# A change to a kernel

A Trainium2 kernel in raw Bass. Each change is traced through the code before it is run; then its result is given, and at the end why.

## The inputs

From the reference program:

~~~python
D_MODEL = 1024
BATCH = 1
SEQ = 1024
DEPTH = 1
DEC_BATCH = 1
DEC_SEQ = 512
PAST_LEN = 128
D_S5 = D_MODEL // 2
S5_GROUP = 16
S5_GROUPS = D_S5 // S5_GROUP
S5_STATE = 64
N_DIR = 2
D_CONV = D_MODEL // 2
CONV_WIDTH = 3
N_MEM = 256
XATTN_HEADS = 4
XATTN_HEAD_DIM = D_MODEL // XATTN_HEADS
D_FF = -(-8 * D_MODEL // (3 * 256)) * 256
N_GATES = 2
D_IN = D_S5 + 3 * D_CONV + N_GATES * D_MODEL
EPS = 1e-6
DT_MIN = 1e-3
DT_MAX = 1e-1
kernel_name = "hybrid_s5_shortconv_memxattn_encoder"
~~~

The reference program's inputs, by name, type and shape:

~~~text
x_prompt: float32 [1, 1024, 1024]
x_sample: float32 [1, 512, 1024]
mem_prompt: float32 [1, 256, 1024]
mem_sample: float32 [1, 256, 1024]
norm_mix_g: float32 [1, 1024]
w_in: float32 [1, 1024, 4096]
b_gate: float32 [1, 2048]
s5_a_re: float32 [1, 2, 32, 64]
s5_a_im: float32 [1, 2, 32, 64]
s5_log_dt: float32 [1, 2, 32]
s5_b_re: float32 [1, 2, 32, 64, 16]
s5_b_im: float32 [1, 2, 32, 64, 16]
s5_c_re: float32 [1, 2, 32, 16, 64]
s5_c_im: float32 [1, 2, 32, 16, 64]
s5_d: float32 [1, 512]
w_glu_a: float32 [1, 512, 1024]
w_glu_b: float32 [1, 512, 1024]
conv_w: float32 [1, 3, 512]
w_conv_out: float32 [1, 512, 1024]
w_o: float32 [1, 1024, 1024]
norm_xattn_g: float32 [1, 1024]
norm_mem_g: float32 [1, 1024]
w_q: float32 [1, 1024, 1024]
w_kv: float32 [1, 1024, 2048]
w_xo: float32 [1, 1024, 1024]
norm_ffn_g: float32 [1, 1024]
w_gate_up: float32 [1, 1024, 5632]
w_down: float32 [1, 2816, 1024]
norm_final_g: float32 [1024]
~~~

## The kernel

This version passes the check below. Parts that the changes do not touch are left out, as marked.

~~~python
import math
import concourse.bass as bass
from concourse import mybir
F32 = mybir.dt.float32
F32R = mybir.dt.float32r
I32 = mybir.dt.int32
ALU = mybir.AluOpType
ACT = mybir.ActivationFunctionType
AX = mybir.AxisListType
P = 128
D = 1024
KT = D // P
T_PROMPT, T_SAMPLE = 1024, 512
T = T_PROMPT + T_SAMPLE
BLK = 512
NB = T // BLK
# ... lines 17 to 19 left out
DH = 512
HT = DH // P
DFF = 2816
FT = DFF // P
EPS = 1e-6
SCALE = HD ** -0.5
GROUPS, GP, NS = 32, 16, 64
GD = 2 * GROUPS
C = 8
NC = T // C
# ... lines 30 to 38 left out
SLOT0, RES0 = {}, {}
# ... lines 40 to 48 left out
G_STEPS = FT
# ... lines 50 to 67 left out
class Count:
# ... lines 69 to 75 left out
    def enter(self, i, each):
        self.base, self.each, self.raised = self.n, each, 0
        self.n = self.base + i * each
    def leave(self, times):
        assert self.raised == self.each, (self.raised, self.each)
        self.n = self.base + times * self.each
def build(nc, io, scratch):
# ... lines 83 to 89 left out
    XN = keep("XN", [2, KT, T], F32R)
# ... lines 91 to 112 left out
    def at(name, kb, shape, dt=F32):
        assert w0 + kb * K + 4 * math.prod(shape) <= nc.sbuf_usable_end, name
        return nc.alloc_sbuf_tensor_at(name, [P] + shape, dt, offset=w0 + int(kb * K))
# ... lines 116 to 126 left out
    PA = at("PA", 88, [16, GD])
    BX, BY, CX, CY, BBX, BBY = (at(n, 36 + 2 * i, [GROUPS, GP]) for i, n in
# ... lines 129 to 141 left out
    H = at("H", 0, [SLOTS, GD])
    U = at("U", 48.5, [GROUPS, NC])
    VT = at("VT", 72.5, [2, 4 * P])
    LL = at("LL", 78.5, [2, 2, LAGS * GP])
    DM = at("DM", 82.5, [GROUPS, GP])
    VN = at("VN", 84.5, [2, 4, P])
    WK = at("WK", 88.5, [2, 4, P])
    BBL = at("BBL", 92.5, [2, 4, GP])
    S1, S2 = at("S1", 91, [2, GD]), at("S2", 92, [2, GD])
    TG = at("TG", 72.5, [2, BLK])
    GS = at("GS", 76.5, [T])
# ... lines 153 to 159 stand in the diff
    SQ2 = at("SQ2", 48, [2, T])
    ACC2 = at("ACC2", 82, [T])
# ... lines 162 to 166 left out
    PB = at("PB", 64, [2, 4, NMEM])
    PT = at("PT", 72, [2, 2, BLK])
# ... lines 169 to 174 stand in the diff
    AF = low("AF", 84, [2, 2, GRP], F32R)
    RINGS = (96, 104, 112, 100, 108, 116)
    EH = [low(f"EH{n}", kb, [BLK], F32R) for n, kb in enumerate(RINGS)]
    EL = [low(f"EL{n}", kb + 2, [BLK], F32R) for n, kb in enumerate(RINGS)]
# ... lines 179 to 198 left out
    PS = [nc.alloc_psum_tensor(f"bank{i}", [P, BLK], F32) for i in range(8)]
    sem = {}
    def S(name):
        if name not in sem:
            sem[name] = nc.alloc_semaphore(name)
        return sem[name]
# ... lines 205 to 208 left out
    res, evac = S("results"), S("evacuated")
    def loop(eng, times):
        return eng.Fori(0, times)
# ... lines 212 to 215 left out
    def blk(b):
        return slice(b * BLK, (b + 1) * BLK)
    def bank(q):
# ... lines 219 to 224 stand in the diff
        return PS[6 + b % 2]
    def gcol(g, b):
# ... lines 227 to 242 left out
    def _(sp):
        def weights(n, parity, i=0):
            if not (isinstance(i, int) and n + 2 * i < 2):
                sp.wait_ge(wlo, n - 1 + 2 * i)
            sp.dma_start(WR[:, parity, :], tile_of(io["W_all"], n + 2 * i)).then_inc(raw[parity], 16)
        weights(0, 0)
        for k in range(0, KT, 2):
            sp.dma_start(MEM[:, k:k + 2, :], io["memT"][:, k:k + 2, :]).then_inc(S(f"mem_in{k // 2}"), 16)
            if k == 0:
                sp.dma_start(gains[:], io["gains"]).then_inc(S("gains_in"), 16)
            if k == 2:
                weights(1, 1)
        for dst, src in ((ones, "ones"), (epsc, "eps"), (sgn, "sgn"), (ident, "ident"),
                         (bgate, "bgate"), (convw, "convw")):
            sp.dma_start(dst[:], io[src]).then_inc(S("consts_in"), 16)
        sp.dma_start(s5d[0:GP, :], io["s5_d"]).then_inc(S("consts_in"), 16)
        weights(2, 0)
        def x_load(k):
            sp.dma_start(XS[k % 4][:], io["xT"][k]).then_inc(S(f"x_in{k % 4}"), 16)
# ... lines 262 to 268 left out
        for j, name in enumerate(("a_re", "a_im", "log_dt")):
            sp.dma_start(PA[:, j, :], io[name]).then_inc(S("params_in"), 16)
# ... lines 271 to 307 left out
        for j in range(4):
            weights(SLOT0["co"] + j + 2, j % 2)
            if j == 0:
                sp.wait_ge(S("cin_lo"), NB * HT)
# ... lines 312 to 314 left out
                for s in range(C):
                    sp.dma_start(U[GP * s:GP * (s + 1)], u_rows[:, s]).then_inc(S("u_in"), 16)
# ... lines 317 to 326 left out
        def s5a(i, last=False):
            for par in range(2):
                it = 2 * i + par
                if not last:
                    sp.wait_ge(S("v_turned"), it + 1)
                    load_v(it + 2, par)
                    sp.wait_ge(S("lags"), it + 1)
                    load_w(it + 2, par)
                sp.wait_ge(S("lags_staged"), it + 1)
# ... lines 336 to 340 left out
        for par in range(2):
            sp.wait_ge(S(f"lags_stored{par}"), 8 * 16)
        for s in range(C):
            sp.dma_start(M_d[GP * s:GP * (s + 1)],
                         L_d[:, :, (C - 1 - s) * GP:(C - 1 - s) * GP + P]).then_inc(S("m_stored"), 16)
# ... lines 346 to 353 left out
        with loop(nc.sync, 8) as i:
            for par in range(2):
                weights(SLOT0["gate"] + par + 2, par, i)
                sp.wait_ge(S("gate_made"), 2 * NB * i + NB * (par + 1))
                sp.dma_start(tile_of(G_d, 2 * i + par), GS[:]).then_inc(S("gate_stored"), 16)
# ... lines 359 to 379 stand in the diff
                sp.wait_ge(S("merged_lo"), NB * (j - 1))
            for dst, src in ((COL, CO_d[j]), (G2L, G_d[KT + j]), (G1L, G_d[j])):
                sp.dma_start(dst[:, b], src).then_inc(S(f"glu_in{b}"), 16)
        glu_loads(0)
        for j in range(KT):
            weights(SLOT0["glu"] + j + 2, j % 2)
# ... lines 386 to 388 left out
        for k in range(2):
            sp.dma_start(XR[:, k, :], io["xT"][k]).then_inc(S(f"xr_in{k}"), 16)
        def wo(i, more_x):
            for par in range(2):
                weights(SLOT0["wo"] + par + 2, par, i)
                if more_x:
                    sp.wait_ge(evac, RES0["wo"] + NB * (par + 1) + 2 * NB * i)
                    sp.dma_start(XR[:, par, :], tile_of(io["xT"], 2 * i + par + 2)).then_inc(S(f"xr_in{par}"), 16)
# ... lines 397 to 414 left out
        for par in range(2):
# ... lines 416 to 424 left out
        for par in range(2):
# ... lines 426 to 444 left out
        def y_store(k, g, c):
            sp.dma_start(io["yT"][k, :, c], HR[:, k, c]).then_inc(S("out_stored"), 16)
# ... lines 447 to 452 left out
        for g in range(2):
# ... lines 454 to 467 left out
            if g == 0:
                raw_load(r + G_RAWS, FFN_W, n + G_ENTRIES - 5)
                raw_load(r + G_RAWS + 1, FFN_W + 1, n + G_ENTRIES - 2)
                for m in range(4, 7):
                    sp.wait_ge(S(f"staged_out{m % 3}"), staged_count(HT - 1, m))
# ... lines 473 to 489 left out
    def _(pool):
        step = Count(S("pool_step"))
        def then(ins):
            step.up(ins)
            pool.wait_ge(step.sem, step.n)
# ... lines 495 to 497 left out
        pool.wait_ge(S("params_made"), 1)
# ... lines 499 to 504 stand in the diff
        step.up(nc.gpsimd.memset(PR[:, 0, :], 1.0))
        then(nc.gpsimd.memset(PI[:, 0, :], 0.0))
        for k in range(1, NPOW):
            tt(T1, PR[:, k - 1, :], AR, ALU.mult)
            tt(T2, PI[:, k - 1, :], AI, ALU.mult)
            tt(PR[:, k, :], T1, T2, ALU.subtract)
# ... lines 511 to 513 left out
        for out, src, n, sign, down in ((PVR, PR, C, 1.0, 0), (PVI, PI, C, plus, 0),
                                        (PWR, PR, NPOW, minus, 1), (PWI, PI, NPOW, -1.0, 1)):
            for d in range(2):
                a = src[:, 0:n, d * GROUPS:(d + 1) * GROUPS]
                then(nc.gpsimd.tensor_scalar(out[:, 0:n, d * GROUPS:(d + 1) * GROUPS],
                                             a[:, ::-1, :] if d == down else a, sign, None, ALU.mult))
        then(nc.gpsimd.tensor_scalar(LR[:], PR[:, C, :], 1.0, None, ALU.mult))
        then(nc.gpsimd.tensor_scalar(LI[:], PI[:, C, :], minus, None, ALU.mult))
        then(nc.gpsimd.tensor_scalar(CIS, CI, plus, None, ALU.mult))
# ... lines 523 to 531 stand in the diff
            tt(bt, BY[:], ci, ALU.mult)
            tt(BBX[:], BX[:], cr, ALU.mult)
            tt(BBX[:], BBX[:], bt, ALU.add)
            tt(bt, BX[:], ci, ALU.mult)
# ... lines 536 to 541 stand in the diff
                    g0 = 8 * i + 4 * par
                    made = 16 * d + 4 * i + 2 * par
                    def powers(a, n):
                        a = a[:, 0:n, bass.ds(d * GROUPS + g0, 4)]
                        return a.rearrange("p k g -> p g k").unsqueeze(3).to_broadcast([P, 4, n, GP])
# ... lines 547 to 550 left out
                    v, w = cut(TB[:, par, :], C), cut(TC[:, par, :], NPOW)
                    pool.wait_ge(S(f"tables_stored{par}"), 32 * (4 * d + i))
                    tt(v, values(BBX, C), powers(PVR, C), ALU.mult)
                    tt(cut(TX, C), values(BBY, C), powers(PVI, C), ALU.mult)
                    nc.gpsimd.tensor_tensor(v, v, cut(TX, C), ALU.add).then_inc(S("tables_made"), 1)
                    pool.wait_ge(S("tables_made"), made + 1)
# ... lines 557 to 562 stand in the diff
                    pool.wait_ge(S("tables_made"), made + 2)
                    pool.dma_start(W_d[:, bass.ds(g0, 4), NPOW * GP * d:NPOW * GP * (d + 1)],
                                   TC[:, par, :].rearrange("p (g c) -> p g c", g=4)
                                   ).then_inc(S(f"tables_stored{par}"), 16)
                step.leave(4)
        with loop(nc.gpsimd, 4) as i:
# ... lines 569 to 585 left out
    def _(pe):
# ... lines 587 to 595 left out
        def dense(q, i, each, par, tiles, ins):
            for r, (cols, b) in enumerate((t, b) for t in tiles for b in range(NB)):
# ... lines 598 to 600 left out
                last.then_inc(res, 1)
        def last_pair(name, norm):
# ... lines 603 to 607 left out
            for k in range(KT):
                for b in range(NB):
# ... lines 610 to 612 left out
                    if k == KT - 1:
                        last.then_inc(res, 1)
# ... lines 615 to 718 left out
        def s5a(i):
            for par in range(2):
                it = 2 * i + par
# ... lines 722 to 725 left out
                if not isinstance(i, int):
                    pe.wait_ge(S("lags_staged"), it - 1)
# ... lines 728 to 737 left out
                pe.wait_ge(S("v_staged"), it + 1)
                if not isinstance(i, int):
                    pe.wait_ge(S("h_fwd"), 2 * (it - 1))
                    pe.wait_ge(S("h_bwd"), 2 * (it - 1))
# ... lines 742 to 759 left out
        pe.wait_ge(evac, RES0["glu"])
        pe.wait_ge(S("scan"), SCAN_STEPS * 5)
        def s5b(i):
            for par in range(2):
                q = 2 * i + par
                pe.wait_ge(S(f"s5b_in{par}"), 32 * (i + 1))
# ... lines 766 to 773 stand in the diff
                        nc.tensor.matmul(o, ML[par][:, g, :], u[:, c0:c0 + n], start=True, stop=False)
                        for d in (1, 0):
                            h = H[:, slot:slot + n, bass.ds(d * GROUPS + QUAD * q + g, 1)].rearrange("p s o -> p (s o)")
                            last = nc.tensor.matmul(o[:, ::-1] if d else o,
                                                    WO[par][:, g, d, :], h, start=False, stop=d == 0)
                    if g % 2:
                        last.then_inc(S("s5_out"), 1)
# ... lines 781 to 787 stand in the diff
        slots("wo", 3, K8, xin, first=1)
        last_pair("wo", 1)
# ... lines 790 to 827 left out
        def xo_part(j, b, ks):
# ... lines 829 to 832 left out
            if k == KT - 1:
                last.then_inc(res, 1)
# ... lines 835 to 871 left out
        def ffn_step(n, p, s, g, first=False, side=False):
            for j, (bk, op) in enumerate(PRODUCTS):
                if side and j == 3:
                    pe.wait_ge(S("side_added"), KT * (g + 1))
                    pe.wait_ge(S("down_added"), 16 * (CHUNKS * g + 2))
                    group_sums(FA)
                pe.wait_ge(S("entry_lo"), n + j + 1)
                if first and g:
                    pe.wait_ge(S(f"xop_in{op}"), 32)
                if first and g == 0:
                    pe.wait_ge(S("x_ready"), j + 1)
                if j == 0 and not (first and g == 0):
                    pe.wait_ge(S("silu"), 2 * s - 1)
                if j == 1 and not (first and g == 0):
                    pe.wait_ge(S("summed"), 5 * s - 3)
                if j == 2:
                    pe.wait_ge(S("first_kept"), s + 1)
                if j == 3:
                    pe.wait_ge(S("summed"), 5 * s + 1)
                if j == 4 and not (first and g == 0):
                    pe.wait_ge(S("summed"), 5 * s)
                if j == 4 and first and g:
                    pe.wait_ge(S("down_added"), 16 * CHUNKS)
                if j == 6:
                    pe.wait_ge(S("summed"), 5 * s + 3)
                fresh = j in (0, 1, 4, 5)
                for a in range(HT):
                    last = product(PS[bk][:, 0:HB], factors((p + j) % RINGF, a), (XH[op][:, a, :], XL[op][:, a, :]),
                                   fresh and a == 0, a == HT - 1, not fresh)
                last.then_inc(S("products"), 1)
# ... lines 902 to 960 left out
    def _(act):
        def copy(out, in_, scale=1.0):
            return nc.scalar.activation(out, in_, ACT.Copy, scale=scale)
        def hi(m, q, i=0, each=0, di=1):
            par = m % 2
            act.wait_ge(raw[par], 16 * (m // 2 + 1) + 16 * di * i)
            act.wait_ge(res, q + each * i)
            copy(WHI[:, par, :], WR[:, par, :]).then_inc(whi, 1)
# ... lines 969 to 972 left out
        def roots(norm):
            for b in range(NB):
                act.wait_ge(S("sums"), NB * norm + b + 1)
                root(RB[:, blk(b)], sums_bank(b)[:]).then_inc(S("root"), 1)
# ... lines 977 to 980 left out
        def x_tile(k):
            act.wait_ge(S(f"x_in{k % 4}"), 16 * (k // 4 + 1))
            copy(XN[:, 0, k, :], XS[k % 4][:], gains[:, 0, k:k + 1]).then_inc(S("x_hi"), 1)
# ... lines 984 to 987 left out
        copy(WHI[:, 0, :], WR[:, 0, :]).then_inc(whi, 1)
        act.wait_ge(S("gains_in"), 16)
        for k in range(KT):
            if k % 2 == 0:
                act.wait_ge(S(f"mem_in{k // 2}"), 16)
            copy(MN[:, 0, k, :], MEM[:, k, :], gains[:, 1, k:k + 1]).then_inc(S("mem_hi"), 1)
        act.wait_ge(raw[1], 16)
        copy(WHI[:, 1, :], WR[:, 1, :]).then_inc(whi, 1)
# ... lines 996 to 1006 left out
        for n in range(3, 2 * KT):
# ... lines 1008 to 1013 stand in the diff
                    root(RB[:, blk(b)], PS[b][:]).then_inc(S("root"), 1)
        def hi_pair(name, i, each, par):
# ... lines 1016 to 1025 stand in the diff
            for jj in range(2):
                j = 2 * i + jj
                for part in range(3):
                    m = 3 * jj + part
                    hi(SLOT0["conv"] + m + 1, RES0["conv"] + NB * m, i, 6 * NB, 3)
                    if part == 1:
# ... lines 1032 to 1035 left out
                    if part == 2:
                        if jj == 1:
                            act.wait_ge(S("tables_made"), 32 * i)
                        for b in range(NB):
# ... lines 1040 to 1042 left out
                            copy(one(CIN, j)[:, 0, blk(b)], TT[:, n % 2, :]).then_inc(S("cin_hi"), 1)
# ... lines 1044 to 1046 left out
        def states_away(it, src, d, signal):
            dst = H[:, :, bass.ds(d * GROUPS + 2 * it, 2)].rearrange("p s g -> p g s")
            src = src[:, 0:2 * NC].rearrange("p (g c) -> p g c", g=2)
            for lo, n, c in ((1, NCP, 0), (SLOT_S + 1, NCS, NCP)):
                copy(dst[:, :, lo:lo + n], src[:, :, c:c + n]).then_inc(signal, 1)
        def s5a(i):
            for par in range(2):
                it = 2 * i + par
                act.wait_ge(S("v_turned"), it + 1)
                if not isinstance(i, int):
                    act.wait_ge(S("states_bwd"), it - 1)
                copy(VT[:, par, :], PS[par][:]).then_inc(S("v_staged"), 1)
                act.wait_ge(S("states_fwd"), it + 1)
# ... lines 1060 to 1065 left out
        def gate(i):
            for par in range(2):
                hi_pair("gate", i, NB, par)
                act.wait_ge(S("gate_stored"), 32 * i + 16 * par)
                copy(bcol[:, par:par + 1], bgate[:, bass.ds(2 * i + par, 1)]).then_inc(S("bias"), 1)
                act.wait_ge(S("bias"), 2 * i + par + 1)
                for b in range(NB):
                    n = NB * par + b
                    act.wait_ge(evac, RES0["gate"] + n + 1 + 2 * NB * i)
                    nc.scalar.activation(GS[:, blk(b)], TG[:, n % 2, :], ACT.Sigmoid, bias=bcol[:, par:par + 1]
                                         ).then_inc(S("gate_made"), 1)
        for par in range(2):
# ... lines 1078 to 1102 stand in the diff
                    j = 2 * i + par
                    hi_pair(name, i, NB, par)
                    act.wait_ge(evac, RES0[name] + NB * (par + 1) + 2 * NB * i)
                    if not isinstance(i, int):
# ... lines 1107 to 1121 left out
        def split_residual(name, norm):
            gain = gains[:, norm + 1, :]
            for k in range(KT):
                if k < KT - 1:
                    act.wait_ge(S("xn_free"), (KT - 1) * (norm - 1) + k + 1)
                else:
                    act.wait_ge(res, RES0[name] + NB * KT)
                    act.wait_ge(evac, RES0[name] + NB * KT)
                copy(XN[:, 0, k, :], HR[:, k, :], gain[:, k:k + 1]).then_inc(S("hn_hi"), 1)
# ... lines 1131 to 1140 left out
        for par in range(2):
# ... lines 1142 to 1152 left out
        for n in range(HEADS * NB):
# ... lines 1154 to 1159 left out
            copy(PT[:, n % 2, 1, :], PS[5][:]).then_inc(S("pt_staged"), 1)
# ... lines 1161 to 1167 left out
        def entry_hi(n, p, src):
            copy(EH[p][:], src).then_inc(S("entry_hi"), 1)
        def next_hi(kind, n, p, s, rg, ru, i):
            if kind in (0, 2):
                act.wait_ge(S(f"raw{rg % RAWS}"), raw_count(rg, i))
            elif kind == 5:
                act.wait_ge(S(f"raw{ru % RAWS}"), raw_count(ru, i))
            else:
                act.wait_ge(S("combined"), 4 * s + {1: 2, 3: 3, 4: 1, 6: 4}[kind])
            entry_hi(n, p, operand(kind, rg, ru))
        def down_hi(m, n, p, rd, i):
            act.wait_ge(S(f"raw{(rd + m // 2) % RAWS}"), raw_count(rd + m // 2, i))
            entry_hi(n, p, down_operand(m, rd))
# ... lines 1181 to 1188 stand in the diff
                if j == 0:
                    if not (isinstance(s, int) and s == 0):
                        act.wait_ge(S("summed"), 5 * s - 3)
                    copy(S1T[:], PS[0][:, 0:HB]).then_inc(S("first_kept"), 1)
                if j == 2:
                    if s == 0:
                        act.wait_ge(S("x_ready"), 5)
                    else:
                        act.wait_ge(S("acts"), 2 * s - 1)
                    nc.scalar.activation(SG1[:], PS[0][:, 0:HB], ACT.Silu).then_inc(S("silu"), 1)
                q = (p + 6 + j) % RINGF
                if j == 0:
                    next_hi(6, n + 6, q, s, rg, ru, i)
                elif follow == "S":
                    next_hi(j - 1, n + 6 + j, q, s + 1, ng, nu, i)
                elif j < 5:
                    down_hi(j - 1, n + 6 + j, q, rd, i)
                elif ng is not None:
                    next_hi(j - 5, n + 6 + j, q, s + 1, ng, nu, i)
                if j in (1, 2) and not fresh:
                    act_hi(s - 1, 1 - odd, j - 1)
                if s == 0 and j < 2:
                    x_hi(T4 + j)
                if side and j in (2, 5):
                    side_square(side[0], side[1] + j // 5)
                if j == 6:
                    act.wait_ge(S("summed"), 5 * s + 5)
                    if not (isinstance(s, int) and s == 0):
                        act.wait_ge(S("acts"), 2 * s)
                    nc.scalar.activation(SG2[:], G2T[:], ACT.Silu).then_inc(S("silu"), 1)
        def down(n, p, s, d, ng, nu, i, side=None, stage=None):
# ... lines 1220 to 1226 left out
        def staged_hi(a, m, f, made):
# ... lines 1228 to 1232 left out
            copy(SH[m % 3][:], SF[f][:]).then_inc(S("staged_hi"), 1)
# ... lines 1234 to 1249 left out
        def side_square(g, k):
            if g and k == 0:
                for m in range(4, 7):
                    act.wait_ge(S(f"staged_out{m % 3}"), staged_count(HT - 1, m))
# ... lines 1254 to 1264 left out
        for j in range(XO_SLOTS):
# ... lines 1266 to 1283 left out
            if j == 15:
                act.wait_ge(res, RES0["ffn"] - 2)
# ... lines 1286 to 1289 left out
        act.wait_ge(res, RES0["ffn"])
# ... lines 1291 to 1293 left out
        for g in range(2):
# ... lines 1295 to 1297 left out
            def pair(i, last=False):
                q = r + 4 + 6 * i
                ffn_step(n + PAIR0 + 18 * i, 2, s + 2 + 2 * i, 0, q, q + 1, "D", q + 2, q + 4, q + 5, 0,
                         side=(g, 2) if i == 0 else None)
                down(n + PAIR0 + 7 + 18 * i, 3, s + 3 + 2 * i, d + i, q + 4, q + 5, 0,
                     side=(g, 4) if i == 0 else None, stage=i - STAGE0 if i >= STAGE0 and g == 0 else None)
                if not last:
                    ffn_step(n + PAIR0 + 11 + 18 * i, 1, s + 3 + 2 * i, 1, q + 4, q + 5, "S", None, q + 6, q + 7, 0,
# ... lines 1306 to 1315 stand in the diff
                    act.wait_ge(S("down_made"), 16 * (d + CHUNKS - 1) + 8 + 2 * m + 2)
                    next_hi(2 + m, n + G_ENTRIES + 2 + m, (2 + m) % RINGF, s + G_STEPS, r + G_RAWS, r + G_RAWS + 1, 0)
# ... lines 1318 to 1321 left out
        for b in range(2):
# ... lines 1323 to 1327 left out
            for k in range(KT - POOL_TILES, KT):
                act.wait_ge(S("final_squares"), KT * b + k + 1)
                copy(HR[:, k, gcol(1, b)], HR[:, k, gcol(1, b)], gains[:, 4, k:k + 1]).then_inc(S("gained"), 1)
        last_root(1)
    @block.vector
    def _(dve):
        step = Count(S("vector_step"))
        def then(ins):
            step.up(ins)
            dve.wait_ge(step.sem, step.n)
        V = nc.vector
# ... lines 1339 to 1356 left out
        def reciprocals(norm):
            for b in range(NB):
                dve.wait_ge(S("root"), NB * norm + b + 1)
                newton(RB[:, blk(b)], sums_bank(b)[:], NT if norm else NT0).then_inc(S("rms"), 1)
# ... lines 1361 to 1378 left out
        def parameters(part):
            if part == 0:
                dve.wait_ge(S("params_in"), 48)
                exp_range(DT)
            elif part == 1:
                exp_series(DT)
            elif part == 2:
                tt(AR, A_RE, DT, ALU.mult)
                tt(AI, A_IM, DT, ALU.mult)
                ts(X11, AI, 1.0 / (2 * math.pi), ROUND, ALU.mult, ALU.add)
                ts(X11, X11, -ROUND, None, ALU.add)
                for turn in TWO_PI:
                    then(V.scalar_tensor_tensor(out=AI, in0=X11, scalar=-turn, in1=AI, op0=ALU.mult, op1=ALU.add))
                ts(AI, AI, 3.1415925, -3.1415925, ALU.min, ALU.max)
                V.tensor_scalar(X9, AI, 1.0, None, ALU.mult).then_inc(S("angles"), 1)
                V.tensor_scalar(X10, AI, 0.5, None, ALU.mult).then_inc(S("angles"), 1)
            elif part == 3:
                exp_range(AR)
            elif part == 4:
                exp_series(E)
            elif part == 5:
                dve.wait_ge(S("sines"), 2)
                tt(X10, X10, X10, ALU.mult)
                ts(X10, X10, -2.0, 1.0, ALU.mult, ALU.add)
                tt(AR, E, X10, ALU.mult)
                tt(AI, E, X9, ALU.mult)
                ts(X11, AR, -1.0, None, ALU.add)
                tt(X12, A_RE, A_RE, ALU.mult)
                tt(X13, A_IM, A_IM, ALU.mult)
                tt(X12, X12, X13, ALU.add)
                then(V.reciprocal(X12, X12))
            elif part == 6:
                tt(X13, X11, A_RE, ALU.mult)
                tt(X14, AI, A_IM, ALU.mult)
                tt(X13, X13, X14, ALU.add)
                tt(CR, X13, X12, ALU.mult)
                tt(X13, AI, A_RE, ALU.mult)
                tt(X14, X11, A_IM, ALU.mult)
                tt(X13, X13, X14, ALU.subtract)
                V.tensor_tensor(CI, X13, X12, ALU.mult).then_inc(S("params_made"), 1)
# ... lines 1419 to 1425 left out
        def key_out(n):
            dve.wait_ge(res, n + 1)
# ... lines 1428 to 1430 left out
        def values_out(half):
            for m in range(M2 // P):
                n = KT + 4 * half + m
                dve.wait_ge(res, KT + 4 * (half + 1))
                if half:
                    dve.wait_ge(S(f"kv_stored{n % 2}"), 16 * (KT // 2 + 2))
                V.tensor_scalar(VVS[:, m, :], PS[4 * half + m][:], rcol[:, m:m + 1], None, ALU.mult).then_inc(evac, 1)
# ... lines 1438 to 1470 left out
        for n in range(3, 2 * KT):
            lo(n + 1)
            if n <= KT:
# ... lines 1474 to 1481 stand in the diff
                    newton(RB[:, blk(b)], PS[b][:], NT0).then_inc(S("rms"), 1)
                    dve.wait_ge(S("rms"), b + 1)
        values_out(1)
        def take(q, i=0, each=0):
            dve.wait_ge(res, q + 1 + each * i)
# ... lines 1487 to 1494 stand in the diff
                dve.wait_ge(S(f"u_stored{j % 2}"), 16)
            for b in range(NB):
                src = take(RES0["u"] + NB * j + b)
# ... lines 1498 to 1506 stand in the diff
            step.up(V.memset(Z[:, col:col + 1], 0.0))
        dve.wait_ge(step.sem, step.n)
        with loop(V, 2) as i:
            step.enter(i, 2)
            for jj in range(2):
# ... lines 1512 to 1540 left out
                for b in range(NB):
                    n = NB * jj + b
                    src = take(q + 6 + b, i, each)
# ... lines 1544 to 1563 left out
        for par in range(2):
# ... lines 1565 to 1573 left out
        def s5a(i):
            for par in range(2):
                it = 2 * i + par
# ... lines 1577 to 1582 left out
                dve.wait_ge(S("states_bwd"), it + 1)
                dst = H[:, :, bass.ds(GROUPS + 2 * it, 2)].rearrange("p s g -> p g s")
                src = PS[4 + par][:, 0:2 * NC].rearrange("p (g c) -> p g c", g=2)
# ... lines 1586 to 1595 left out
        def advance(slot, both):
# ... lines 1597 to 1602 left out
            half = P // 2
# ... lines 1604 to 1613 left out
        def gates(i, both, slot, steps):
            for par in range(2):
                lo(SLOT0["gate"] + par + 1, 2 * i)
                for b in range(NB):
                    n = NB * par + b
                    src = take(RES0["gate"] + n, i, 2 * NB)
                    if both != "first" or n >= 2:
                        dve.wait_ge(S("gate_made"), n - 1 + 2 * NB * i)
                    V.tensor_tensor(TG[:, n % 2, :], src, RB[:, blk(b)], ALU.mult).then_inc(evac, 1)
# ... lines 1623 to 1625 left out
        with V.Fori(1, 4) as i:
            scan.enter(i - 1, 80)
            gates(i, True, 16 * i, (8, 8))
            scan.leave(3)
        with V.Fori(4, 7) as i:
            scan.enter(i - 4, 90)
            gates(i, False, 18 * i - 8, (9, 9))
            scan.leave(3)
        gates(7, False, SCAN_STEPS - 10, (10, 0))
# ... lines 1635 to 1646 stand in the diff
                lo(SLOT0["glu"] + par + 1, 2 * i)
                dve.wait_ge(S("merged_lo"), NB * par + 2 * NB * i)
                for b in range(NB):
                    V.tensor_copy(SB[:, blk(b)], take(q + b, i, 12)).then_inc(evac, 1)
# ... lines 1651 to 1655 left out
                for b in range(NB):
                    n = NB * par + b
                    src = take(q + NB + b, i, 12)
                    dve.wait_ge(S("glu_gate"), n + 1 + 2 * NB * i)
                    V.tensor_tensor(SB[:, blk(b)], src, SB[:, blk(b)], ALU.mult).then_inc(evac, 1)
                    dve.wait_ge(evac, q + NB + b + 1 + 12 * i)
                    dve.wait_ge(S(f"glu_in{par}"), 48 * (i + 1))
                    tt(SB[:, blk(b)], SB[:, blk(b)], G1L[:, par, blk(b)], ALU.mult)
                    dve.wait_ge(S("gated_conv"), j + 1)
                    V.tensor_tensor(SB[:, blk(b)], SB[:, blk(b)], G2L[:, par, blk(b)], ALU.add
                                    ).then_inc(S("merged"), 1)
# ... lines 1667 to 1673 stand in the diff
            V.tensor_tensor(ACC2[:], ACC2[:], sq, ALU.add).then_inc(S("squares_added"), 1)
        def residual(name, norm, first):
            def pair(i):
                for par in range(2):
# ... lines 1678 to 1681 left out
                    for b in range(NB):
                        src = take(RES0[name] + NB * par + b, i, 2 * NB)
                        h = one(HR, j)[:, blk(b)]
                        V.tensor_tensor(h, src, XR[:, par, blk(b)] if first else h, ALU.add).then_inc(evac, 1)
# ... lines 1686 to 1691 left out
            def last(j):
                for b in range(NB):
                    src = take(RES0[name] + NB * j + b)
# ... lines 1695 to 1697 left out
                    V.tensor_tensor(h, src, XR[:, j % 2, blk(b)] if first else h, ALU.add).then_inc(evac, 1)
# ... lines 1699 to 1765 left out
        def entry_lo(n, p, src):
            dve.wait_ge(S("entry_hi"), n + 1)
            V.tensor_tensor(EL[p][:], src, EH[p][:].bitcast(F32), ALU.subtract).then_inc(S("entry_lo"), 1)
        def combine_two(s, rg, ru, i):
            gate, up = RAW[rg % RAWS], RAW[ru % RAWS]
            dve.wait_ge(S(f"raw{ru % RAWS}"), raw_count(ru, i))
            V.tensor_tensor(SW[0][:], up[:, 0:BLK], up[:, BLK:], ALU.add).then_inc(S("combined"), 1)
            dve.wait_ge(S(f"raw{rg % RAWS}"), raw_count(rg, i))
            dve.wait_ge(S("combined"), 4 * s + 1)
            V.tensor_tensor(SW[1][:], SW[0][:], gate[:, 0:BLK], ALU.subtract).then_inc(S("combined"), 1)
        def combine_rest(s, rg, ru):
            gate, up = RAW[rg % RAWS], RAW[ru % RAWS]
            V.tensor_tensor(SW[2][:], gate[:, 0:BLK], up[:, 0:BLK], ALU.subtract).then_inc(S("combined"), 1)
            dve.wait_ge(S("combined"), 4 * s + 2)
            V.tensor_tensor(SW[3][:], gate[:, BLK:], SW[1][:], ALU.subtract).then_inc(S("combined"), 1)
# ... lines 1781 to 1786 left out
        def gated(s, b):
            dve.wait_ge(S("silu"), 2 * s + b + 1)
            dve.wait_ge(S("summed"), 5 * s + (4, 3)[b])
            up, gate = (UP1, UP2)[b], (SG1, SG2)[b]
            V.tensor_tensor(up[:], up[:], gate[:], ALU.mult).then_inc(S("acts"), 1)
# ... lines 1792 to 1798 stand in the diff
                    if not fresh:
                        gated(s - 1, 0)
                if j == 2 and not fresh:
                    gated(s - 1, 1)
                    gated_lo(s - 1, 1 - odd, 0)
                if j == 3:
# ... lines 1805 to 1807 left out
                    if not fresh:
                        gated_lo(s - 1, 1 - odd, 1)
                if j == 4:
                    if s:
                        dve.wait_ge(S("act_lo"), 2 * s)
# ... lines 1813 to 1819 stand in the diff
                if s == 0 and j == 4:
                    x_lo(B22)
                q = (p + 6 + j) % RINGF
                if follow == "S" and j == 1:
                    dve.wait_ge(S("entry_lo"), n + 7)
                    combine_rest(s + 1, ng, nu)
# ... lines 1826 to 1855 left out
        def down(n, p, s, d, g, ng, nu, i, side=None, stage=None, y=None):
# ... lines 1857 to 1941 left out
        for j in range(XO_SLOTS):
# ... lines 1943 to 1981 left out
            for b in range(2):
                dve.wait_ge(res, RES0["xo"] + 2 * j + b + 1)
# ... lines 1984 to 1988 left out
        for g in range(2):
# ... lines 1990 to 1992 left out
            def pair(i, last=False):
                q = r + 4 + 6 * i
                ffn_step(n + PAIR0 + 18 * i, 2, s + 2 + 2 * i, 0, q, q + 1, "D", q + 2, q + 4, q + 5, 0,
                         side=(g, 2) if i == 0 else None, recip=(1 + g, 1) if i == 2 else None, at=4)
                down(n + PAIR0 + 7 + 18 * i, 3, s + 3 + 2 * i, d + i, g, q + 4, q + 5, 0,
                     side=(g, 4) if i == 0 else None, stage=i - STAGE0 if i >= STAGE0 and g == 0 else None,
                     y=i - SIDE if i >= SIDE and g else None)
                if not last:
                    ffn_step(n + PAIR0 + 11 + 18 * i, 1, s + 3 + 2 * i, 1, q + 4, q + 5, "S", None, q + 6, q + 7, 0,
# ... lines 2002 to 2014 stand in the diff
                    for k in range(KT):
# ... lines 2016 to 2047 left out
def kernel(**inputs):
# ... lines 2049 to 2061 left out
    glu = np.concatenate([tiles(a["w_glu_b"][0]), tiles(a["w_glu_a"][0])], 2)
# ... lines 2063 to 2079 left out
    half = np.where(np.arange(P) < P // 2, -1.0, 1.0)
# ... lines 2081 to 2097 left out
    io = {}
    for name, v in arrays.items():
        arrays[name] = np.ascontiguousarray(v)
        io[name] = nc.dram_tensor(name, v.shape, F32, kind="ExternalInput").ap()
    io["yT"] = nc.dram_tensor("yT", (KT, P, T), F32, kind="ExternalOutput").ap()
# ... lines 2103 to 2110 left out
~~~

## The check

Each version is built for the chip and then run in the instruction-level simulator with its race detector on. The run must end, and the outputs must be finite and agree with the reference within bounds. A version can fail by a data race, a semaphore race, a deadlock, NaN or inf, wrong values, a read of memory that it has not written, or a refusal by the build. The simulator fills memory that was never written with NaN and refuses most reads of bytes that still belong to an earlier tile. The race detector takes semaphore waits and drains, with what follows from them, as order. Queue order serves between TensorE's matmuls and transposes, except in the row-tile case below; on another engine it does not order a compute instruction's write after an earlier compute instruction's read, whatever the distance. It also counts as data races, when nothing orders them, two engines on one PSUM bank and 32-partition quadrant, reads included; two matmuls from different row tiles of one tiling mode into one bank and quadrant; and two Pool instructions in which different Q7 cores both read or both write the same 16 partitions, the cores being counted from each operand's start partition. A wait on an engine's compute instruction covers its earlier compute instructions. Most reads of SBUF or PSUM bytes last written under another tensor's name are refused, padding included.

## Change 1, to the kernel above

~~~diff
--- before.py
+++ after.py
@@ -153,7 +153,6 @@
     WO = [at(f"WO{n}", kb, [QUAD, 2, P]) for n, kb in enumerate((82.5, 72.5))]
     ML = [at(f"ML{n}", kb, [QUAD, P]) for n, kb in enumerate((86.5, 76.5))]
     YHL = at("YHL", 0, [2, HT, T], F32R)
-    YL = at("YL", 48.5, [HT, C, NC])
     G1L, G2L, COL = at("G1L", 48, [2, T]), at("G2L", 60, [2, T]), at("COL", 72, [2, T])
     SB = at("SB", 84, [T])
     HR = at("HR", 0, [KT, T])
@@ -169,6 +168,7 @@
     QL = at("QL", 80, [2, 2, BLK])
     def low(name, kb, shape, dt=F32):
         return nc.alloc_sbuf_tensor_at(name, [P] + shape, dt, offset=base + int(kb * K))
+    YL = low("YL", 0, [HT, C, NC])
     XH = [low(f"XH{n}", 12 * n, [HT, HB], F32R) for n in range(7)]
     XL = [low(f"XL{n}", 12 * n + 6, [HT, HB], F32R) for n in range(7)]
     XF = [low(f"XF{n}", 12 * n + 6, [HT, HB]) for n in range(7)]
@@ -219,6 +219,8 @@
         return PS[(q - RES0["u"]) % RING]
     def key_bank(n):
         return PS[n % 4]
+    def y_part(low, k):
+        return YHL[:, low, k] if k else XN[:, low, KT - 1]
     def xo_bank(j, b):
         return PS[6 + b if j == XO_SLOTS - 1 else 2 * (j % 3) + b][:, 0:HB]
     def sums_bank(b):
@@ -359,21 +361,21 @@
         sp.wait_ge(S("gate_stored"), 16 * 2 * KT)
         s5b_loads(1)
         y_rows = Y_d.rearrange("(t p) g c -> g p t c", p=GP)
-        def load_y(k):
-            sp.wait_ge(S(f"y_stored{k}"), 32)
-            for g in range(P // GP):
+        def load_y(q):
+            k, half = q // 2, q % 2
+            sp.wait_ge(S(f"y_stored{k}"), 16 * (half + 1))
+            for g in range(4 * half, 4 * half + 4):
                 sp.dma_start(YL[GP * g:GP * (g + 1), k], y_rows[8 * k + g]).then_inc(S(f"y_in{k}"), 16)
         quads = GROUPS // QUAD
         for q in range(quads):
+            if q:
+                load_y(q - 1)
             sp.wait_ge(S("y_made"), 2 * (q + 1))
             g = slice(QUAD * q, QUAD * (q + 1))
             sp.dma_start(Y_d[:, g, :], U[:, g, :]).then_inc(S(f"y_stored{q // 2}"), 16)
             if q + 2 < quads:
                 s5b_loads(q + 2)
-            if q % 2 == 0 and q:
-                load_y(q // 2 - 1)
-        load_y(HT - 1)
-        sp.wait_ge(S("y_lo"), HT)
+        load_y(quads - 1)
         def glu_loads(j):
             b = j % 2
             if j >= 2:
@@ -499,6 +501,8 @@
         pool.wait_ge(S("rms"), NB)
         for par in range(2):
             pool.wait_ge(S(f"kv_stored{par}"), 128)
+        for dst, src in ((BX, "BX"), (BY, "BY"), (CX, "CX"), (CY, "CY")):
+            pool.dma_start(dst[:], io[src][0]).then_inc(S("bc_in"), 16)
         AR, AI, CR, CI, CIS = (PA[:, j, :] for j in (3, 4, 5, 6, 7))
         T1, T2 = TX[:, 0:GD], TX[:, GD:2 * GD]
         plus, minus = sgn[:, 0:1], sgn[:, 1:2]
@@ -523,9 +527,11 @@
         for d in range(2):
             if d:
                 pool.wait_ge(S("bb_stored"), 16)
-            for dst, src in ((BX, "BX"), (BY, "BY"), (CX, "CX"), (CY, "CY")):
-                pool.dma_start(dst[:], io[src][d]).then_inc(S("bc_in"), 16)
-            pool.wait_ge(S("bc_in"), 64 * (d + 1))
+                pool.wait_ge(S("bc_in"), 96)
+                for dst, src in ((CX, "CX"), (CY, "CY")):
+                    pool.dma_start(dst[:], io[src][1]).then_inc(S("bc_in"), 16)
+            else:
+                pool.wait_ge(S("bc_in"), 64)
             cr, ci = (a[:, d * GROUPS:(d + 1) * GROUPS].unsqueeze(2).to_broadcast([P, GROUPS, GP])
                       for a in (CR, CIS))
             bt = TX[:, 0:GROUPS * GP].rearrange("p (g q) -> p g q", q=GP)
@@ -536,6 +542,9 @@
             tt(BBY[:], BY[:], cr, ALU.mult)
             tt(BBY[:], BBY[:], bt, ALU.subtract)
             pool.dma_start(BB_d[d], BBX[:]).then_inc(S("bb_stored"), 16)
+            if d == 0:
+                for dst, src in ((BX, "BX"), (BY, "BY")):
+                    pool.dma_start(dst[:], io[src][1]).then_inc(S("bc_in"), 16)
             with loop(nc.gpsimd, 4) as i:
                 step.enter(i, 8)
                 for par in range(2):
@@ -557,6 +566,8 @@
                     pool.dma_start(V_d[:, bass.ds(g0, 4), d, :],
                                    TB[:, par, 0:4 * P].rearrange("p (g c) -> p g c", g=4)
                                    ).then_inc(S(f"tables_stored{par}"), 16)
+                    if d:
+                        pool.wait_ge(S("bc_in"), 128)
                     tt(w, values(CX, NPOW), powers(PWR, NPOW), ALU.mult)
                     tt(cut(TX, NPOW), values(CY, NPOW), powers(PWI, NPOW), ALU.mult)
                     nc.gpsimd.tensor_tensor(w, w, cut(TX, NPOW), ALU.add).then_inc(S("tables_made"), 1)
@@ -766,8 +777,8 @@
                 for g in range(QUAD):
                     n = g // 2
                     if g % 2 == 0 and not isinstance(i, int):
-                        pe.wait_ge(S("y_made"), 2 * (q - 1) + n + 1)
-                    out = PS[2 * par + n][:, g % 2 * NC:(g % 2 + 1) * NC]
+                        pe.wait_ge(S("y_made"), 2 * q + n - 3)
+                    out = PS[4 + 2 * par + n][:, g % 2 * NC:(g % 2 + 1) * NC]
                     u = one(U, QUAD * q + g)
                     for c0, n, slot in ((0, NCP, 0), (NCP, NCS, SLOT_S)):
                         o = out[:, c0:c0 + n]
@@ -781,7 +792,8 @@
         s5b(0)
         with nc.tensor.Fori(1, 4) as i:
             s5b(i)
-        yin = lambda k, b: (YHL[:, 0, k, blk(b)], YHL[:, 1, k, blk(b)])
+        yin = lambda k, b: (y_part(0, k)[:, blk(b)], y_part(1, k)[:, blk(b)])
+        pe.wait_ge(S("y_made"), GROUPS // 2 - 2)
         first_half_pair("glu", lambda k: (S("y_lo"), k + 1), yin)
         slots("glu", 4, K4, yin, first=1)
         first_pair("wo", lambda k: (S("merged_lo"), NB * (k + 1)))
@@ -1008,6 +1020,10 @@
             hi(n + 1, n)
             if n in X_SLOT:
                 x_tile(X_SLOT[n])
+            if n == KT + 4:
+                act.wait_ge(S("angles"), 2)
+                nc.scalar.activation(PA[:, 9, :], PA[:, 9, :], ACT.Sin).then_inc(S("sines"), 1)
+                nc.scalar.activation(PA[:, 10, :], PA[:, 10, :], ACT.Sin).then_inc(S("sines"), 1)
             if n == KT + 5:
                 for b in range(NB):
                     act.wait_ge(S("sums"), b + 1)
@@ -1016,10 +1032,6 @@
             hi(SLOT0[name] + par + 1, RES0[name] + each * par, i, 2 * each)
         for j in range(4):
             hi(SLOT0["u"] + j + 1, RES0["u"] + NB * j)
-            if j == 0:
-                act.wait_ge(S("angles"), 2)
-                nc.scalar.activation(PA[:, 9, :], PA[:, 9, :], ACT.Sin).then_inc(S("sines"), 1)
-                nc.scalar.activation(PA[:, 10, :], PA[:, 10, :], ACT.Sin).then_inc(S("sines"), 1)
         with loop(nc.scalar, 2) as i:
             for par in range(2):
                 act.wait_ge(S(f"kv_stored{par}"), 128 * i)
@@ -1078,25 +1090,34 @@
             act.wait_ge(S(f"lags_stored{par}"), 128)
         with loop(nc.scalar, 8) as i:
             gate(i)
+        def y_split(k):
+            act.wait_ge(S(f"y_in{k}"), 128)
+            copy(y_part(0, k).rearrange("p (c t) -> p c t", t=C), YL[:, k].rearrange("p t c -> p c t")
+                 ).then_inc(S("y_hi"), 1)
         for it in range(GROUPS // 2):
             act.wait_ge(S("s5_out"), it + 1)
-            nc.scalar.activation(U[:, 2 * it:2 * it + 2, :], PS[it % 4][:, 0:2 * NC].rearrange(
+            nc.scalar.activation(U[:, 2 * it:2 * it + 2, :], PS[4 + it % 4][:, 0:2 * NC].rearrange(
                 "p (g c) -> p g c", g=2), ACT.Gelu_apprx_tanh).then_inc(S("y_made"), 1)
-        for k in range(HT):
-            act.wait_ge(S(f"y_in{k}"), 128)
-            copy(YHL[:, 0, k].rearrange("p (c t) -> p c t", t=C), YL[:, k].rearrange("p t c -> p c t")
-                 ).then_inc(S("y_hi"), 1)
-        with loop(nc.scalar, 4) as i:
+            if it == GROUPS // 4:
+                y_split(0)
+        for k in range(1, HT):
+            y_split(k)
+        def glu(i):
             for par in range(2):
                 j = 2 * i + par
                 hi_pair("glu", i, 6, par)
                 for b in range(NB):
                     act.wait_ge(evac, RES0["glu"] + 6 * par + b + 1 + 12 * i)
                     nc.scalar.activation(SB[:, blk(b)], SB[:, blk(b)], ACT.Sigmoid).then_inc(S("glu_gate"), 1)
+                if isinstance(i, int) and par:
+                    act.wait_ge(res, RES0["glu"] + 6 * KT)
                 for b in range(NB):
                     act.wait_ge(S("merged"), NB * par + b + 1 + 2 * NB * i)
                     apart()
                     copy(one(XN[:, 0], j)[:, blk(b)], SB[:, blk(b)]).then_inc(S("merged_hi"), 1)
+        with loop(nc.scalar, 3) as i:
+            glu(i)
+        glu(3)
         def residual(name, norm):
             def pair(i):
                 for par in range(2):
@@ -1181,8 +1202,10 @@
         def act_hi(s, kk, b):
             act.wait_ge(S("acts"), 2 * s + b + 1)
             copy(AF[:, 0, kk, acol(b)], (UP1, UP2)[b][:]).then_inc(S("act_hi"), 1)
-        def ffn_step(n, p, s, odd, rg, ru, follow, rd, ng, nu, i, fresh=False, side=None, roots=None):
+        def ffn_step(n, p, s, odd, rg, ru, follow, rd, ng, nu, i, fresh=False, side=None, roots=None, close=False):
             for j in range(7):
+                if close and j == 6:
+                    act_hi(s, odd, 0)
                 act.wait_ge(S("products"), 7 * s + j + 1)
                 if roots and j == 3:
                     group_roots(roots, lambda b: gcol(2 - roots, b), sums_bank)
@@ -1306,10 +1329,9 @@
                              side=(g, 6) if i == 0 else None, roots=1 + g if i == 1 else None)
                 else:
                     ffn_step(n + PAIR0 + 11 + 18 * i, 1, s + 3 + 2 * i, 1, q + 4, q + 5, "D", q + 6,
-                             q + 8 if g == 0 else None, q + 9, 0)
+                             q + 8 if g == 0 else None, q + 9, 0, close=True)
             for i in range(CHUNKS - 1):
                 pair(i, last=i == CHUNKS - 2)
-            act_hi(s + G_STEPS - 1, 1, 0)
             act_hi(s + G_STEPS - 1, 1, 1)
             if g == 0:
                 for m in range(4):
@@ -1474,8 +1496,19 @@
                 key_out(n - 1)
             if n in X_SLOT:
                 x_tile(X_SLOT[n])
+            if n == 6:
+                parameters(0)
+                parameters(1)
+            if n == KT + 3:
+                parameters(2)
             if n == KT + 4:
                 values_out(0)
+            if n == KT + 5:
+                parameters(3)
+                parameters(4)
+            if n == 2 * KT - 1:
+                parameters(5)
+                parameters(6)
             if n == KT + 6:
                 for b in range(NB):
                     dve.wait_ge(S("root"), b + 1)
@@ -1487,8 +1520,6 @@
             return bank(q)[:]
         for par in range(2):
             dve.wait_ge(S(f"kv_stored{par}"), 128)
-        for part in range(5):
-            parameters(part)
         for j in range(4):
             lo(SLOT0["u"] + j + 1)
             if j >= 2:
@@ -1498,9 +1529,6 @@
                 V.tensor_tensor(UB[:, j % 2, :, b * 64:(b + 1) * 64].rearrange("p s c -> p c s"),
                                 src.rearrange("p (c s) -> p c s", s=C),
                                 RB[:, blk(b)].rearrange("p (c s) -> p c s", s=C), ALU.mult).then_inc(evac, 1)
-            if j == 0:
-                parameters(5)
-                parameters(6)
         for par in range(2):
             dve.wait_ge(S(f"u_stored{par}"), 32)
         for col in (0, T_PROMPT + 1, T + 2):
@@ -1635,12 +1663,11 @@
         assert scan.n == 5 * SCAN_STEPS
         for k in range(HT):
             dve.wait_ge(S("y_hi"), k + 1)
-            V.tensor_tensor(YHL[:, 1, k].rearrange("p (c t) -> p c t", t=C),
+            V.tensor_tensor(y_part(1, k).rearrange("p (c t) -> p c t", t=C),
                             YL[:, k].rearrange("p t c -> p c t"),
-                            YHL[:, 0, k].rearrange("p (c t) -> p c t", t=C).bitcast(F32), ALU.subtract
+                            y_part(0, k).rearrange("p (c t) -> p c t", t=C).bitcast(F32), ALU.subtract
                             ).then_inc(S("y_lo"), 1)
-        with loop(V, 4) as i:
-            step.enter(i, 2 * NB)
+        def glu(i):
             for par in range(2):
                 j = 2 * i + par
                 q = RES0["glu"] + 6 * par
@@ -1667,7 +1694,11 @@
                     if b:
                         merged_lo(b - 1)
                 merged_lo(NB - 1)
-            step.leave(4)
+        with loop(V, 3) as i:
+            step.enter(i, 2 * NB)
+            glu(i)
+            step.leave(3)
+        glu(3)
         def add_squares(norm, k, sq):
             dve.wait_ge(S("squares"), KT * (norm - 1) + k + 1)
             dve.wait_ge(S("squares_added"), KT * (norm - 1) + k)
@@ -1792,7 +1823,8 @@
         def gated_lo(s, kk, b):
             dve.wait_ge(S("act_hi"), 2 * s + b + 1)
             rest(AF[:, 1, kk, acol(b)], (UP1, UP2)[b][:], AF[:, 0, kk, acol(b)]).then_inc(S("act_lo"), 1)
-        def ffn_step(n, p, s, odd, rg, ru, follow, rd, ng, nu, i, fresh=False, side=None, recip=None, at=None):
+        def ffn_step(n, p, s, odd, rg, ru, follow, rd, ng, nu, i, fresh=False, side=None, recip=None, at=None,
+                     close=False):
             for j in range(7):
                 if j == 1:
                     with_first(U2T, 1, S1T, (S("first_kept"), s + 1), j, s)
@@ -1813,7 +1845,11 @@
                     with_first(UP2, 2, U3T, (S("summed"), 5 * s + 2), j, s)
                 if j == 5:
                     with_first(UP1, 3, U3T, (S("summed"), 5 * s + 2), j, s)
+                    if close:
+                        gated(s, 0)
                 if j == 6:
+                    if close:
+                        gated_lo(s, odd, 0)
                     with_first(G2T, 2, U2T, (S("summed"), 5 * s + 1), j, s)
                 if s == 0 and j == 1:
                     x_lo(T4)
@@ -2002,13 +2038,11 @@
                              side=(g, 6) if i == 0 else None, recip=(1 + g, 0) if i == 1 else None, at=6)
                 else:
                     ffn_step(n + PAIR0 + 11 + 18 * i, 1, s + 3 + 2 * i, 1, q + 4, q + 5, "D", q + 6,
-                             q + 8 if g == 0 else None, q + 9, 0)
+                             q + 8 if g == 0 else None, q + 9, 0, close=True)
             for i in range(CHUNKS - 1):
                 pair(i, last=i == CHUNKS - 2)
             f, dl = s + G_STEPS - 1, d + CHUNKS - 1
-            gated(f, 0)
             gated(f, 1)
-            gated_lo(f, 1, 0)
             gated_lo(f, 1, 1)
             if g == 0:
                 for b in range(2):
~~~

### Trace

1. The diff in order.
- YL moves from `at("YL", 48.5)` to `low("YL", 0)`, 24 KiB. `y_part` puts y tile 0 in `XN[:, low, 7]` and tiles 1 to 3 in YHL.
- SP: `load_y` goes per quad and waits `16 * (half + 1)`. The wait `y_lo >= HT` goes.
- Pool: the first BX, BY, CX, CY loads come earlier, and the second set is split BX/BY then CX/CY, on `bc_in`.
- PE: s5b outputs use PS[4..7], waiting `y_made >= 2q+n-3`. A wait `y_made >= 14` precedes glu.
- ACT: Sin moves to n = 12, `y_split(0)` comes after it = 8, glu becomes a loop of 3 plus `glu(3)`, and `close` brings `act_hi(s, odd, 0)` forward.
- DVE: the parameter parts move to n = 6, 11, 13, 15. y_lo goes through `y_part`, glu is split, and `close` brings forward `gated` and `gated_lo`.

2. s5b banks. Evacuation it = 2q+n uses bank 4 + it%4 on both sides: PE has `PS[4 + 2 * par + n]`, ACT `PS[4 + it % 4]`. Reuse needs it-4 evacuated, so `y_made >= it-3 = 2q+n-3`. At q=2, n=0 that is 1; at q=7, n=1 it is 12. Both are exact. First use at q=0,1: `pe.wait_ge(evac, RES0["glu"])` covers the gate results. Earlier ACT reads of any bank precede the weight copies in ACT's gate loop, which the later gate matmuls need.

3. Can glu hit banks still being read by Gelu? The pending items at `y_made >= 14` are it=14 and 15, in banks 6 and 7. RING is left out. Static bank choice inside loops of 6, 12 and 18 results wants a divisor of 6, so glu would use at most banks 0 to 5. Banks 4 and 5 (it=12,13) are released by exactly 14. No conflict shows.

4. Quad loads. At q=1, `load_y(0)` waits `y_stored0 >= 16` with one store issued; the second store follows it. At q=2, `load_y(1)` waits 32. The last, `load_y(7)`, waits `y_stored3 >= 32`. Rows 8k+4half+0..3 are groups 4q..4q+3, which that store wrote. Each `y_in{k}` collects 8 DMAs, 128, as ACT waits.
Could `y_split(0)` stall the chain that feeds it? It follows it=8, so y_made is 9. The SP needs y_made 4 for the second store, then issues `load_y(1)`. It closes without further Gelus.

5. New home of YL. Base is left out; XL reaches 84 and the rings start at 96, consistent with base being the start of the 96 KiB XN. YL would then cover XN[0, 0..3]. The first load follows `y_made >= 2`, hence s5b matmuls queued after every gate matmul, the last readers of normalised x. The next XN writers there are merged_hi copies, after `merged`, which DVE raises after all four y_lo reads of YL. ACT's own YL reads raised y_hi before those. The order holds both ways.

6. y tile 0 in XN[.,7], at 42..48 and 90..96 KiB of XN, misses YL. Its ACT write follows s5_out, so gate reads are over; DVE writes the low part after `y_hi`. PE waits y_lo before use. The operands stay F32R with [P, T] shape, as YHL.
Is it overwritten by merged tile 7 too early? `act.wait_ge(res, RES0["glu"] + 6 * KT)` precedes the write in `glu(3)`, par=1. Does that wait deadlock? DVE does b=0, then b=1, then merged_lo(0), needing merged_hi. Evacuations up to q+4 are done by then; result q+5 needs only an older bank and weights already staged. PE runs no wo work before it. The wait is satisfied.

7. YHL tiles 1..3 overlap H at 0. Their ACT writes follow the wait for s5_out 16, so all H reads are complete. DVE's low writes follow those through y_hi.

8. Removed SP wait on y_lo. `glu_loads(0)` writes G1L, G2L at 48..72 over U (48.5..72.5), and COL over WO1/ML1. All U stores are awaited: y_stored0..3 each reach 32 by `load_y(1,3,5,7)`. `y_made >= 16` implies s5_out 16, so PE reads of U, WO and ML ended. YL no longer lies there, which was what the old wait protected.

9. Pool loads. The first set gives 64, awaited at d=0. BX/BY for d=1 are issued after the `tt` results that read them were awaited; d=1 waits 96 with exactly six DMAs issued. CX/CY readers in the d=0 loop are awaited through `tt`, then two DMAs raise 128, awaited before `values(CX, NPOW)`. No ambiguous partial count. Now that params_made comes earlier, does Pool lose an order over bytes 36..44? It still waits `rms >= NB` and both `kv_stored >= 128`, which cover x tiles, newton scratch and all K/V stores with their matmuls.

10. Parameters. Parts run 0..6 in order. ACT's Sin at n=12 waits angles 2, raised by DVE at n=11; DVE waits sines 2 at n=15. DVE at n=11 needs ACT's copy for tile 12 and ACT's x tile work of n=11, made before Sin. No cycle. `params_in` is waited at n=6; the loads stand on SP before the left-out lines 271 to 307, but lines 262 to 268 and the places of NT0 and the staging tiles relative to PA (88..92) are left out. If NT0 shared those bytes, E would be lost between n=13 and 15. Nothing printed shows it.

11. glu split. The DVE loop raises 6 steps per trip with `step.leave(3)`; `glu(3)` runs on linearly from there. With i=3, `take` waits q+1+36 and `one(..., 6 or 7)` is static.

12. FFN close. Summed order is U2T 5s+1, U3T 5s+2, UP2 5s+3, UP1 5s+4, G2T 5s+5. `gated(s, 0)` at j=5 waits 5s+4 and silu 2s+1, raised by ACT at j=2. ACT at j=6 waits acts 2s+1 before products 7s+7, and `gated_lo` waits act_hi 2s+1. ACT at j=5 waits only for products 7s+6 and, with g == 0, a raw tile, so DVE is not awaited in a circle. AF column odd was last read by the down before this step, which products 7s+1 and later cover in TensorE order. The Trainium skill states that matmuls start and complete in program order. The leftover `gated(f, 1)` and `gated_lo(f, 1, 1)` keep the counts at 2f+2, with f = s+21 being the last step.

13. Weighing. No fault follows from the printed lines. The riskiest access is y tile 0 in XN[.,7], closed by the wait for `RES0["glu"] + 6 * KT`. The remaining doubt is the parameters run early against unseen scratch and unseen SP load order. The forecast is a pass.

Verdict before the run: it passes the check (chance of passing: 77 in 100).

### Result

The version passed the check. It also gave the right result on a Trainium2 chip.

## Why change 1 passed

A near version failed with a data race:

~~~text
PsumBankConflict: PSUM bank conflict (core 0): PE WRITE(bank0) and the earlier Activation READ(bank0) both use PSUM bank 0, partitions 0-31, and nothing orders them: the earlier instruction is Activation instruction #234 and engine PE is only synchronized with Activation instructions through #233.
Prior Instruction I-13469 : ACT Activation wait:S[s5_out]>=13 out=[dt.float32@U_107_set+4608:[[6144, 128], [1, 384]]] in=[dt.float32@bank0_set:[[512, 128], [1, 384]], 0, 1, 0] func=ActivationFunctionType.Gelu_apprx_tanh  update:S[y_made]++1
[cut]
~~~

From that version to this one:

~~~diff
--- before.py
+++ after.py
@@ -779,5 +779,5 @@
                     if g % 2 == 0 and not isinstance(i, int):
                         pe.wait_ge(S("y_made"), 2 * q + n - 3)
-                    out = PS[2 * par + n][:, g % 2 * NC:(g % 2 + 1) * NC]
+                    out = PS[4 + 2 * par + n][:, g % 2 * NC:(g % 2 + 1) * NC]
                     u = one(U, QUAD * q + g)
                     for c0, n, slot in ((0, NCP, 0), (NCP, NCS, SLOT_S)):
@@ -794,4 +794,5 @@
             s5b(i)
         yin = lambda k, b: (y_part(0, k)[:, blk(b)], y_part(1, k)[:, blk(b)])
+        pe.wait_ge(S("y_made"), GROUPS // 2 - 2)
         first_half_pair("glu", lambda k: (S("y_lo"), k + 1), yin)
         slots("glu", 4, K4, yin, first=1)
@@ -1096,5 +1097,5 @@
         for it in range(GROUPS // 2):
             act.wait_ge(S("s5_out"), it + 1)
-            nc.scalar.activation(U[:, 2 * it:2 * it + 2, :], PS[it % 4][:, 0:2 * NC].rearrange(
+            nc.scalar.activation(U[:, 2 * it:2 * it + 2, :], PS[4 + it % 4][:, 0:2 * NC].rearrange(
                 "p (g c) -> p g c", g=2), ACT.Gelu_apprx_tanh).then_inc(S("y_made"), 1)
             if it == GROUPS // 4:
~~~

The easiest place to break was the start of glu. Before the change every `y_hi` stood behind all 16 Gelus in the ACT queue, so PE's wait on `y_lo` covered their PSUM reads. Now `y_split(0)` follows the Gelu of it = 8, and `y_lo` of tile 0 covers only nine.

PE's own last s5b wait, `2 * q + n - 3`, is 12 at q=7, n=1, covering it = 0 to 11. The near version kept s5b in PS[0..3] and had no further wait. Its message names the Gelu waiting `s5_out` >= 13, which is it = 12, reading bank0 (12 % 4), with U offset 4608 = 24 * 192. PE is synchronized through #233 and this is #234, which matches 12. The PE write is likely the first glu matmul group.

This version puts s5b in PS[4..7], and `pe.wait_ge(S("y_made"), GROUPS // 2 - 2)` waits for 14. That releases banks 4 and 5 (it = 12, 13); it = 14 and 15 may still read banks 6 and 7. That glu stays off those two is likely, since RING and the helper are left out, and the pass agrees.

The rule, from the message and the PSUM page: two engines may not access one bank and quadrant unordered, reads included. Moving the banks without the wait, or the reverse, is not run.

The trace in hindsight. Steps 2 and 3 decided it: 4 + it % 4 on both sides, reuse waits of 1 and 12, and 14 releasing banks 4 and 5 all recount correctly. They did not say why `y_made` needs a new wait, namely that `y_lo` of tile 0 no longer stands behind all the Gelus.



Step 3 guessed the six-bank ring. Steps 5, 9, 10 and parts of 6 and 12 rest on left-out lines: base, scratch places, the SP lines around the parameter loads, slot helpers and CHUNKS. The pass settles in the simulator the doubt over early parameters and NT0, and the placement of YL. The right result on the chip agrees for that run.

To carry over. When one piece of a split or staging loop moves ahead of later PSUM reads on its engine, recheck which of those reads the consumer's semaphore still covers, and compare the uncovered ones bank by bank with the consumer's next writes.
